# A change to a kernel

A Trainium2 kernel in Tile. Each change is traced through the code before it is run; then its result is given, and at the end why.

## The inputs

From the reference program:

~~~python
D_MODEL = 1024
BATCH = 1
SEQ = 512
DEPTH = 1
D_FF = 2816
RMS_EPS = 1e-6
N_DIR = 2
D_HYENA = 512
HYENA_ORDER = 2
HYENA_BANDS = 16
HYENA_EMB = 2 * HYENA_BANDS + 1
HYENA_FFN = 64
HYENA_MIN_DECAY = abs(math.log(1e-2)) / 1.5
HYENA_MAX_DECAY = abs(math.log(1e-2)) / 0.3
FILTER_EPS = 1e-6
D_RWKV = 512
RWKV_HEAD = 64
RWKV_HEADS = D_RWKV // RWKV_HEAD
DECAY_LORA = 64
AAA_LORA = 64
GATE_LORA = 160
GN_EPS = 64e-5
N_HY_IN = 3 * D_HYENA
N_RW_IN = 3 * D_RWKV + N_DIR * (DECAY_LORA + AAA_LORA) + GATE_LORA
N_GATE = 2 * D_MODEL
N_IN = N_HY_IN + N_RW_IN + N_GATE
DEPTH_2 = 2
N_A = DEPTH_2 // 2
N_B = DEPTH_2 - N_A
A_HEADS = 8
A_QK_DIM = D_MODEL // 2 // A_HEADS
A_V_DIM = D_MODEL // A_HEADS
A_QK_W = A_HEADS * A_QK_DIM
A_V_W = A_HEADS * A_V_DIM
A_IN_WIDTH = 2 * A_QK_W + A_V_W + 2 * A_HEADS + A_V_W
A_CHUNK = 128
B_HEADS = 8
B_Q_LORA = 384
B_KV_LORA = 256
B_NOPE = 128
B_ROPE = 64
B_V = 128
B_QBLOCK = 128
ROPE_THETA = 10000.0
D_FF_2 = 4 * D_MODEL
EPS = 1e-6
def setup_inputs(seed=0):
    out = dict(first_inputs(seed))
    for name, value in second_inputs(seed + 1).items():
        if name != "x":
            out[name + "_2"] = value
    return out
def setup_inputs(seed=0):
    import zlib
    import numpy as np
    out = dict(_drawn_inputs(seed))
    spreads = {}
    factors = {'rw_w2': 3.657,
     'rw_k_k': 5.124,
     'rw_k_a': 3.487,
     'rw_ln_w': 4.85,
     'rw_ln_b': 8.0,
     'ffn2_norm': 3.066,
     'norm_g_2': 3.071,
     'a_head_g_2': 8.0,
     'kv_ada_b_2': 3.66,
     'kv_norm_g_2': 8.0,
     'kv_latent_g_2': 8.0,
     'b_q_latent_g_2': 8.0}
    for name, (base, spread) in spreads.items():
        noise = np.random.default_rng([zlib.crc32(name.encode()), seed]).standard_normal(out[name].shape)
        drawn = base * np.exp(spread * noise) if base else spread * noise
        out[name] = __import__('jax').numpy.asarray(drawn.astype(out[name].dtype))
    for name, factor in factors.items():
        out[name] = (out[name] * factor).astype(out[name].dtype)
    return out
~~~

## The kernel

This version passes the check below. Parts that the changes do not touch are left out, as marked.

~~~python
import math
from contextlib import ExitStack
import numpy as np
import concourse.bacc as bacc
import concourse.bass as bass
import concourse.tile as tile
from concourse import mybir
from concourse.bass_utils import run_bass_kernel_spmd
F32 = mybir.dt.float32
F32R = mybir.dt.float32r
I32 = mybir.dt.int32
AF = mybir.ActivationFunctionType
ALU = mybir.AluOpType
AX = mybir.AxisListType
PSUM = bass.MemoryType.PSUM
DRAM = bass.MemoryType.DRAM
EXP_HALF = math.exp(-0.5)
TWO_PI = 2.0 * math.pi
EVEN_ODD = np.concatenate([np.arange(0, 512, 2), np.arange(1, 512, 2)])
HALVES = (slice(0, 256), slice(256, 512))
_VECS = [
    ("g1", 8), ("gm", 8), ("g2", 8), ("gf", 8), ("hcw", 36), ("hcb", 12), ("mu", 32), ("a0", 8),
# ... lines 23 to 26 left out
_COL = {}
# ... lines 28 to 31 left out
N_COLS = _n
_CST = [
# ... lines 34 to 36 left out
_CS = {}
# ... lines 38 to 41 left out
N_CST = _n
N_EARLY = _CS["inv"]
def _columns(v):
    v = np.asarray(v).reshape(-1)
    pad = -len(v) % 128
    if pad:
        v = np.concatenate([v, np.zeros(pad, v.dtype)])
    return v.reshape(-1, 128).T
def _pad_cols(w, n):
    return np.concatenate([w, np.zeros(w.shape[:-1] + (n - w.shape[-1],), w.dtype)], axis=-1)
def _blocks(w):
    k, m = w.shape
    return np.ascontiguousarray(w.reshape(k // 128, 128, m // 128, 128).transpose(2, 1, 0, 3))
def _flat(w):
    b = _blocks(w)
    return np.ascontiguousarray(b.transpose(1, 0, 2, 3).reshape(128, -1, 128))
def _wide(w):
    k, m = w.shape
    return np.ascontiguousarray(w.reshape(k // 256, 2, 128, m // 512, 512).transpose(3, 0, 2, 1, 4))
def _constants():
    c = np.zeros((128, N_CST), np.float64)
    def put(name, v):
        v = np.asarray(v)
        c[: v.shape[0], _CS[name]: _CS[name] + v.shape[1]] = v
# ... lines 66 to 77 left out
    put("inv", np.tile((10000.0 ** (-np.arange(32) / 32.0))[:, None], (4, 1)))
# ... lines 79 to 125 left out
    kb = f["kv_w_b_2"].reshape(256, 8, 2, 128)
# ... lines 127 to 140 left out
        g1=f["ffn1_norm"], gm=f["mix_norm"], g2=f["ffn2_norm"], gf=f["final_norm"], hcw=f["hy_conv_w"],
# ... lines 142 to 150 left out
class _Pool:
    def __init__(s, K, name, side):
        s.K = K
        s.cm = K.tc.tile_pool(name=name, bufs=1, side=side, reuse_waits="tile")
        s.pool = s.cm.__enter__()
    def t(s, tag, bufs=1, dt=F32, shape=(128, 512)):
        s.K.n += 1
        return s.pool.tile(list(shape), dt, name=f"{tag}{s.K.n}", tag=tag, bufs=bufs)
    def pair(s, tag, bufs=1):
        t = s.t(tag, bufs, F32R, (128, 2, 512))
        return t[:, 0, :], t[:, 1, :]
    def load(s, tag, bufs, src, rows=128):
        t = s.t(tag, bufs)
        s.K.nc.sync.dma_start(t[0:rows, :], src)
        return t
    def close(s):
        s.cm.__exit__(None, None, None)
def _run(steps):
    for _ in steps:
        pass
def _step(side, n):
    for _ in range(n):
        next(side, None)
class _Kernel:
    NRAW, NW, NHOLD, NMM, NSM = 3, 3, 5, 4, 4
    def __init__(s, tc, nc, a, ctx):
        s.tc, s.nc, s.a, s.n = tc, nc, a, 0
        s.cp = ctx.enter_context(tc.tile_pool(name="const", bufs=1))
        s.pp = ctx.enter_context(tc.tile_pool(name="ps", bufs=1, space=PSUM))
        s.dp = ctx.enter_context(tc.tile_pool(name="dr", bufs=1, space=DRAM))
# ... lines 181 to 189 left out
    def mm(s):
        s.n += 1
        return s.pp.tile([128, 512], F32, name=f"mm{s.n}", tag="mm", bufs=s.NMM)
    def sm(s):
        s.n += 1
        return s.pp.tile([128, 512], F32, name=f"sm{s.n}", tag="sm", bufs=s.NSM)
    def const(s, shape, dt=F32):
        s.n += 1
        return s.cp.tile(list(shape), dt, name=f"c{s.n}")
    def dram(s, shape, dt=F32):
        s.n += 1
        return s.dp.tile(list(shape), dt, name=f"d{s.n}")
    def pool(s, name, side="left"):
        return _Pool(s, name, side)
    def col(s, name, k=0):
        o = _COL[name] + k
        return s.cols[:, o:o + 1]
    def cs(s, name, lo=0, hi=None):
        w, o, c = dict(_CST)[name], _CS[name], s.cst
        if o >= N_EARLY:
            o, c = o - N_EARLY, s.cst2
        return c[:, o + lo:o + (w if hi is None else hi)]
    def late(s, X):
        s.cst2 = X.t("cst2", shape=(128, N_CST - N_EARLY))
        s.nc.scalar.dma_start(s.cst2[:, :], s.a["cst"][:, N_EARLY:])
    def wload(s, ap, hold=False):
        nc = s.nc
        k = ap.shape[1]
        raw = s.wp.t("wr", s.NRAW, F32, (128, 8, 128))
        hi, lo = [(s.hp if hold else s.wp).t(n, s.NHOLD if hold else s.NW, F32R, (128, 8, 128)) for n in ("wh", "wl")]
        nc.sync.dma_start(raw[:, 0:k, :], ap)
        nc.scalar.copy(hi[:, 0:k, :], raw[:, 0:k, :])
        nc.vector.tensor_tensor(lo[:, 0:k, :], raw[:, 0:k, :], hi[:, 0:k, :].bitcast(F32), ALU.subtract)
        return hi, lo
    def split(s, src, pair, scale=None):
        nc = s.nc
        hi, lo = pair
        if scale is None:
            nc.scalar.copy(hi, src)
            nc.vector.tensor_tensor(lo, src, hi.bitcast(F32), ALU.subtract)
        else:
            nc.scalar.activation(hi, src, AF.Copy, scale=scale)
            nc.vector.scalar_tensor_tensor(lo, src, scale, hi.bitcast(F32), ALU.mult, ALU.subtract)
        return pair
    def mac(s, ps, w, x, start, stop):
        nc = s.nc
        (whi, wlo), (xhi, xlo) = w, x
        nc.tensor.matmul(ps, whi, xhi, start=start, stop=False)
        nc.tensor.matmul(ps, whi, xlo, start=False, stop=False)
        nc.tensor.matmul(ps, wlo, xhi, start=False, stop=stop)
    def linear(s, ps, ap, xs):
        n = ap.shape[1]
        parts = -(-n // 8)
        step = -(-n // parts)
        ws = [s.wload(ap[:, i:min(i + step, n)]) for i in range(0, n, step)]
        for k in range(n):
            hi, lo = ws[k // step]
            s.mac(ps, (hi[:, k % step, :], lo[:, k % step, :]), xs[k], k == 0, k == n - 1)
    def columns(s, blocks, xs, put):
        for m, ap in enumerate(blocks):
            ps = s.mm()
            s.linear(ps[:, :], ap, xs)
            put(m, slice(0, 512), ps[:, :])
    def weights(s):
        s.n += 1
        s.gp = s.pool(f"xg{s.n}", "right")
        s.xg, s.rg = [s.gp.pair("xg", 8) for _ in range(8)], s.gp.t("rg")
        s.wp = s.pool(f"w{s.n}", "right")
    def unweights(s):
        s.wp.close()
        s.gp.close()
    def hold(s, side="right"):
        s.n += 1
        s.hp = s.pool(f"hold{s.n}", side)
    def unhold(s):
        s.hp.close()
    def project(s, blocks, xs, put, then):
        ws = []
        for ts in HALVES:
            for m, ap in enumerate(blocks):
                if len(ws) == m:
                    ws.append(s.wload(ap, m < s.NHOLD))
                ps, (hi, lo) = s.mm(), ws[m]
                for k in range(len(xs)):
                    s.mac(ps[:, ts], (hi[:, k, :], lo[:, k, :]), [z[:, ts] for z in xs[k]], k == 0, k == len(xs) - 1)
                put(m, ts, ps[:, ts])
            then(ts)
    def lead(s, blocks, xs, hold=True, between=None):
        ws = [s.wload(ap, hold) for ap in blocks]
        ps = [s.mm() if hold and i < s.NMM else s.sm() for i in range(len(blocks))]
        for ts in HALVES:
            for k in range(len(xs)):
                for (hi, lo), p in zip(ws, ps):
                    s.mac(p[:, ts], (hi[:, k, :], lo[:, k, :]), [z[:, ts] for z in xs[k]], k == 0, k == len(xs) - 1)
            if between and ts == HALVES[0]:
                between()
        return ps
    def flat(s, ap):
        n, w = ap.shape[1], None
        for i in range(n):
            if i % 8 == 0:
                w = s.wload(ap[:, i:min(i + 8, n)])
            yield w[0][:, i % 8, :], w[1][:, i % 8, :]
# ... lines 293 to 308 left out
    def rstd(s, P, acc, n, eps=0, ones=None, tag="rs"):
        nc = s.nc
        ps = s.sm()
        nc.tensor.matmul(ps[:, :], s.ones[:, :] if ones is None else ones, acc[:, :], start=True, stop=True)
        r = P.t(tag)
        nc.scalar.activation(r[:, :], ps[:, :], AF.Sqrt, scale=1.0 / n, bias=s.eps[:, eps:eps + 1])
        nc.vector.reciprocal(r[:, :], r[:, :])
        return r
    def sumsq(s, P, acc, src, tag="sq"):
        nc = s.nc
        sq = P.t(tag, 2)
        nc.scalar.activation(sq[:, :], src, AF.Square)
        if acc is not None:
            nc.gpsimd.tensor_tensor(sq[:, :], acc[:, :], sq[:, :], ALU.add)
        return sq
# ... lines 324 to 334 left out
        ps = s.sm()
# ... lines 336 to 340 left out
    def prep(s, P, x, gname):
        def half(ts):
            for k in range(8):
                s.split(x[k][:, ts], [z[:, ts] for z in s.xg[k]], s.col(gname, k))
            _run(s.squares(P, x, ts, 1024, s.rg[:, ts]))
        return half
    def normed(s, P, x, gname):
        nc, rs = s.nc, s.rg
        def half(ts):
            _run(s.squares(P, x, ts, 1024, rs[:, ts]))
            for k in range(8):
                t = P.t("g2", 3, shape=(128, 256))
                nc.vector.scalar_tensor_tensor(t[:, :], x[k][:, ts], s.col(gname, k), rs[:, ts], ALU.mult, ALU.mult)
                s.split(t[:, :], [z[:, ts] for z in s.xg[k]])
        return half
    def shifted(s, P, x, rs, mods, ts):
        nc = s.nc
        for k in range(8):
            t = P.t("g2", 3, shape=(128, 256))
            sc, sh = mods[0][:, k:k + 1], mods[1][:, k:k + 1]
            hi, lo = [z[:, ts] for z in s.xg[k]]
            nc.vector.scalar_tensor_tensor(t[:, :], x[k][:, ts], sc, rs[:, ts], ALU.mult, ALU.mult)
            nc.scalar.activation(hi, t[:, :], AF.Identity, bias=sh)
            nc.vector.scalar_tensor_tensor(lo, t[:, :], sh, hi.bitcast(F32), ALU.add, ALU.subtract)
    def modulated(s, P, x, mods):
        rs = P.t("rs", 2)
        def half(ts):
            _run(s.squares(P, x, ts, 1024, rs[:, ts]))
            s.shifted(P, x, rs, mods, ts)
        return rs, half
    def residual(s, P, x, y, gcol, ts):
        nc = s.nc
        rs = P.t("rs", 2)
        _run(s.squares(P, y, ts, 1024, rs[:, ts]))
        for k in range(8):
            t = P.t("g2", 3, shape=(128, 256))
            nc.vector.scalar_tensor_tensor(t[:, :], y[k][:, ts], gcol[:, k:k + 1], rs[:, ts], ALU.mult, ALU.mult)
            (nc.vector, nc.gpsimd)[k % 3 == 0].tensor_tensor(x[k][:, ts], x[k][:, ts], t[:, :], ALU.add)
    def mlp(s, X, x, l, gcol, follow, beside=None):
        nc, a = s.nc, s.a
        hs = s.xg
        first = s.lead([a["mlp1"][l, f] for f in range(5)], hs)
        s.unhold()
        P = s.pool(f"mlp{l}")
        y = [P.t("y", 8) for _ in range(8)]
        side = iter(beside() if beside else ())
        for q in range(4):
            h = []
            for f in range(8 * q, 8 * q + 8):
                if f < len(first):
                    ps = first[f]
                else:
                    ps = s.mm()
                    s.linear(ps[:, :], a["mlp1"][l, f], hs)
                t = P.t("r", 3)
                nc.scalar.activation(t[:, :], ps[:, :], AF.Relu)
                nc.gpsimd.tensor_tensor(t[:, :], t[:, :], t[:, :], ALU.mult)
                h.append(s.split(t[:, :], P.pair("h", 8)))
                _step(side, 2 if f > 7 else 0)
            def put(m, ts, ps):
                if q == 0:
                    nc.scalar.copy(y[m][:, ts], ps)
                else:
                    nc.vector.tensor_tensor(y[m][:, ts], y[m][:, ts], ps, ALU.add)
                _step(side, 2)
# ... lines 406 to 413 left out
                def then(ts):
                    s.residual(X, x, y, gcol, ts)
                    after(ts)
# ... lines 417 to 419 left out
    def ffn(s, X, x, wgu, wdn, follow, beside=None, rate=2, first=None, groups=(8, 7, 7)):
        nc, xg, rs = s.nc, s.xg, s.rg
        f0, first = 0, first or s.lead([wgu[f, j] for f in range(2) for j in range(2)], xg)
        s.unhold()
        P = s.pool("ffn")
        side = iter(beside() if beside else ())
        for n in groups:
            h = []
            for f in range(f0, f0 + n):
                if 2 * f < len(first):
                    pg, pu = first[2 * f:2 * f + 2]
                else:
                    pg, pu = s.mm(), s.mm()
                    s.linear(pg[:, :], wgu[f, 0], xg)
                    s.linear(pu[:, :], wgu[f, 1], xg)
                t1, t2 = P.t("g", 2), P.t("up", 2)
                nc.vector.tensor_tensor(t1[:, :], pg[:, :], rs[:, :], ALU.mult)
                nc.scalar.activation(t1[:, :], t1[:, :], AF.Silu)
                nc.vector.tensor_tensor(t2[:, :], pu[:, :], rs[:, :], ALU.mult)
                nc.gpsimd.tensor_tensor(t1[:, :], t1[:, :], t2[:, :], ALU.mult)
                h.append(s.split(t1[:, :], P.pair("h", max(groups))))
                _step(side, rate if f > 5 else 0)
            def put(m, ts, ps):
                nc.vector.scalar_tensor_tensor(x[m][:, ts], ps, 0.5, x[m][:, ts], ALU.mult, ALU.add)
                _step(side, rate)
# ... lines 445 to 456 left out
def _reduce(K, ang, n):
    nc = K.nc
    big = 12582912.0
    nc.vector.tensor_scalar(n, ang, 1.0 / TWO_PI, big, ALU.mult, ALU.add)
    nc.vector.tensor_scalar(n, n, big, None, ALU.subtract)
    c1 = 6.28125
    c2 = float((np.array([TWO_PI - c1], np.float32).view(np.uint32) & np.uint32(0xFFFFF000)).view(np.float32)[0])
    c3 = float(np.float32(TWO_PI - c1 - c2))
    for c in (c1, c2, c3):
        nc.vector.scalar_tensor_tensor(ang, n, -c, ang, ALU.mult, ALU.add)
def _sin(K, ang):
    lim = 3.1415925
    K.nc.vector.tensor_scalar(ang, ang, lim, -lim, ALU.min, ALU.max)
    K.nc.scalar.activation(ang, ang, AF.Sin)
def _dft(K, P, j, shape, width=1536):
    raw = P.t("kt", shape=(128, width))[:, 0:1024]
    K.nc.sync.dma_start(raw, K.a["dft"][j])
    pair = [P.t(f"dft{j}", 2, F32R, (128, 1024)) for _ in range(2)]
    K.split(raw, [t[:, :] for t in pair])
    return [t.rearrange("p (k n) -> p k n", k=shape) for t in pair]
def _filters(K, kd):
    nc, a = K.nc, K.a
    P = K.pool("filters", "right")
# ... lines 480 to 484 left out
    ps = K.sm()
    nc.tensor.matmul(ps[0:64, :], w12[0:34, 0:64], feats[0:34, :], start=True, stop=True)
    nc.vector.tensor_scalar(h1[0:64, :], ps[0:64, :], K.col("fr")[0:64, :], None, ALU.mult)
    sn = P.t("f1")
# ... lines 489 to 491 left out
    ps = K.sm()
# ... lines 493 to 498 left out
    c0, s0 = [_dft(K, P, j, 4) for j in (2, 3)]
    for o in range(2):
        for hf in range(2):
# ... lines 502 to 540 left out
            for f in range(2):
                eo = []
                for e in range(2):
                    ps = K.sm()
                    for ri, mat in enumerate((c0, s0)):
                        for m in range(2):
                            K.mac(ps[:, 256 * ri:256 * ri + 256], [z[:, 2 * e + m, 128 * f:128 * f + 128] for z in mat],
                                  pq[2 * (2 * e + m) + ri], m == 0, m == 1)
                    eo.append(ps)
                od, kt = P.t("od"), P.t("kt", shape=(128, 1536)).rearrange("p (j r c) -> p j r c", j=2, r=3)
                nc.scalar.copy(od[:, :], eo[1][:, :])
                for j, op in enumerate((ALU.add, ALU.subtract)):
                    nc.vector.tensor_tensor(kt[:, j, 0:2, :], eo[0].rearrange("p (r c) -> p r c", r=2),
                                            od.rearrange("p (r c) -> p r c", r=2), op)
                    nc.vector.tensor_tensor(kt[:, j, 0:2, :], kt[:, j, 0:2, :], rn.to_broadcast([128, 2, 256]), ALU.mult)
                nc.gpsimd.tensor_tensor(kt[:, :, 0, :], kt[:, :, 0, :], db.to_broadcast([128, 2, 256]), ALU.add)
                nc.gpsimd.tensor_copy(kt[:, :, 2, :], kt[:, :, 0, :])
                nc.sync.dma_start(kd[o, hf, f], kt)
                yield
    P.close()
def _win_rest(K, P, ud, gd):
    nc, a = K.nc, K.a
    for m in range(12):
        ps = K.mm()
        K.linear(ps[:, :], a["w_in"][16 + m], K.xg)
        u = P.t("u", 2)
        nc.scalar.activation(u[:, :], ps[:, :], AF.Identity, scale=K.col("hcw", 12 + m), bias=K.col("hcb", m))
        nc.vector.scalar_tensor_tensor(u[:, 1:512], ps[:, 0:511], K.col("hcw", m), u[:, 1:512], ALU.mult, ALU.add)
        nc.vector.scalar_tensor_tensor(u[:, 0:511], ps[:, 1:512], K.col("hcw", 24 + m), u[:, 0:511], ALU.mult, ALU.add)
        nc.sync.dma_start(ud[m], u[:, :])
    for m in range(16):
        ps = K.mm()
        K.linear(ps[:, :], a["w_in"][28 + m], K.xg)
        u = P.t("u", 2)
        nc.scalar.activation(u[:, :], ps[:, :], AF.Sigmoid)
        nc.sync.dma_start(gd[m], u[:, :])
def _hyena(K, P, mats, ud, kd, yd):
    nc = K.nc
    cm, sn, ci = mats
    si = _dft(K, P, 5, 2)
    def pair(tag, bufs):
        t = P.t(tag, bufs, F32R, (128, 2, 256))
        return t[:, 0, :], t[:, 1, :]
    def tok(src):
        for tt in range(4):
            ps = K.mm()
            o = 256 * (tt % 2) + tt // 2
            for p in range(2):
                nc.tensor.transpose(ps[:, 128 * p:128 * p + 128], src[p][:, o:o + 255:2], K.cs("ident"))
            yield tt, ps[:, 0:256]
    def spectrum(o, hf, zt):
        out = []
        for f in range(2):
            kt = P.t("kt", shape=(128, 1536))
            nc.sync.dma_start(kt[:, :], kd[o, hf, f])
            kt = kt.rearrange("p (j c) -> p j c", j=2)
            eo = []
            for e in range(2):
                ps = K.mm()
                for ri, mat in enumerate((cm, sn)):
                    for k in range(2):
                        K.mac(ps[:, 256 * ri:256 * ri + 256], [z[:, 2 * e + k, 128 * f:128 * f + 128] for z in mat],
                              zt[2 * e + k], k == 0, k == 1)
                eo.append(ps)
            od = P.t("od")
            nc.scalar.copy(od[:, :], eo[1][:, :])
            ys = []
            for j, op in enumerate((ALU.add, ALU.subtract)):
                v, ms = P.t("v", 2), [P.t("m", 2) for _ in range(2)]
                nc.vector.tensor_tensor(v[:, :], eo[0][:, :], od[:, :], op)
                for r, m in enumerate(ms):
                    nc.vector.tensor_tensor(
                        m[:, :], v[:, :], kt[:, j, 256 * r:256 * r + 512], ALU.mult)
                for r, m in enumerate(ms):
                    nc.vector.tensor_tensor(v[:, 256 * r:256 * r + 256], m[:, 0:256], m[:, 256:512],
                                            ALU.add if r else ALU.subtract)
                ys.append(v)
            ab = []
            for op in (ALU.add, ALU.subtract):
                t = P.t("m", 2)
                nc.vector.tensor_tensor(t[:, :], ys[0][:, :], ys[1][:, :], op)
                ab.append(K.split(t[:, :], P.pair("ab", 8)))
            out.append(ab)
        return out
    def channels(hf):
        zt = [K.split(ps, pair("zt", 6)) for _, ps in tok([P.load("ut", 2, ud[8 + 2 * hf + p]) for p in range(2)])]
        ab = spectrum(0, hf, zt)
        yield
        zt = []
        for tt, pt in tok([P.load("ut", 2, ud[2 * hf + p]) for p in range(2)]):
            x1t = P.t("x1t", 4, shape=(128, 256))
            nc.scalar.copy(x1t[:, :], pt)
            ps = K.mm()[:, 0:256]
            for f in range(2):
                for ri, mat in enumerate((ci, si)):
                    K.mac(ps, [z[:, f, 128 * tt:128 * tt + 128] for z in mat],
                          [z[:, 256 * ri:256 * ri + 256] for z in ab[f][tt // 2]], f + ri == 0, f + ri == 2)
            nc.vector.tensor_tensor(x1t[:, :], ps, x1t[:, :], ALU.mult)
            zt.append(K.split(x1t[:, :], pair("zt", 6)))
        yield
        ab = spectrum(1, hf, zt)
        yield
        for p in range(2):
            x2 = P.load("ut", 2, ud[4 + 2 * hf + p])
            ps = K.mm()
            for e in range(2):
                for f in range(2):
                    for ri, mat in enumerate((ci, si)):
                        o = 256 * ri + 128 * p
                        K.mac(ps[:, 256 * e:256 * e + 256], [z[:, o:o + 128] for z in ab[f][e]],
                              [z[:, f, 256 * e:256 * e + 256] for z in mat], f + ri == 0, f + ri == 2)
            z = P.t("v", 2)
            for e in range(2):
                nc.vector.tensor_tensor(z[:, e:512:2], ps[:, 256 * e:256 * e + 256], x2[:, e:512:2], ALU.mult)
            nc.sync.dma_start(yd[2 * hf + p], z[:, :])
    steps = [channels(hf) for hf in range(2)]
    for _ in range(4):
        for z in steps:
            next(z, None)
def _c8(x):
    return x.rearrange("p (c t) -> p c t", c=8)
def _rwkv_in(K, P1, F, first, order, rd, sd):
    nc, a = K.nc, K.a
    c0 = F.t("c0", shape=(128, 16))
    o = _COL["mu"]
    nc.vector.tensor_tensor(c0[:, :], K.cols[:, o:o + 16], K.cols[:, o + 16:o + 32], ALU.add)
    nc.vector.tensor_scalar(c0[:, :], c0[:, :], -1.0, 1.0, ALU.mult, ALU.add)
    tdad = {}
    for i, m in enumerate(order):
        if i < len(first):
            ps = first[i]
        else:
            ps = K.mm()
            K.linear(ps[:, :], a["w_in"][m], K.xg)
        u = F.t(f"tdad{m}") if m in (12, 13) else P1.t("u", 2)
        nc.scalar.activation(u[:, :], ps[:, :], AF.Copy, scale=c0[:, m:m + 1])
        nc.vector.scalar_tensor_tensor(u[:, 1:512], ps[:, 0:511], K.col("mu", m), u[:, 1:512], ALU.mult, ALU.add)
        nc.vector.scalar_tensor_tensor(u[:, 0:511], ps[:, 1:512], K.col("mu", 16 + m), u[:, 0:511], ALU.mult, ALU.add)
        if m == 12:
            nc.scalar.activation(u[:, :], u[:, :], AF.Tanh)
        if m in (12, 13):
            tdad[m] = u
        elif m >= 14:
            nc.scalar.activation(u[:, :], u[:, :], AF.Sigmoid)
            nc.sync.dma_start(sd[m - 14], u[:, :])
        else:
            nc.sync.dma_start(rd[m], u[:, :])
        if 4 <= m < 8:
            kk, sq = F.t("e1"), F.t("e2")
            nc.scalar.activation(kk[:, :], u[:, :], AF.Copy, scale=K.col("kk", m - 4))
            nc.gpsimd.tensor_tensor(sq[:, :], kk[:, :], kk[:, :], ALU.mult)
            ps = K.sm()
            nc.tensor.matmul(ps[:, :], K.cs("blk"), sq[:, :], start=True, stop=True)
            nc.vector.tensor_scalar(sq[:, :], ps[:, :], 1e-24, None, ALU.max)
            nc.scalar.activation(sq[:, :], sq[:, :], AF.Sqrt)
            nc.vector.reciprocal(sq[:, :], sq[:, :])
            nc.vector.tensor_tensor(kk[:, :], kk[:, :], sq[:, :], ALU.mult)
            nc.sync.dma_start(rd[12 + m], kk[:, :])
    return tdad[12], tdad[13]
class _Dir:
    def __init__(s, d):
        s.d = d
        s.order = list(range(8)) if d == 0 else list(range(7, -1, -1))
        s.b1, b2 = (0, 1) if d == 0 else (1, 0)
        s.r1, s.r2 = slice(32 * s.b1, 32 * s.b1 + 32), slice(32 * b2, 32 * b2 + 32)
def _rwkv_front(K, P, F, D, td, ad, rd, kdd):
    nc, a, d = K.nc, K.a, D.d
    w2, a2 = F.load("w2", 1, a["rw2"]), F.load("a2", 1, a["ra2"])
    omka = F.t("omka", shape=(128, 4))
    nc.vector.tensor_scalar(omka[:, :], K.cols[:, _COL["ka"]:_COL["ka"] + 4], -1.0, 1.0, ALU.mult, ALU.add)
    w0b = F.load("w0b", 1, a["rw0"][d:d + 1, :].to_broadcast([128, 512]))
    D.ar, D.bk, D.pc = [], [], P.t("pc", 2, shape=(128, 32))
    D.ga, D.gr = [], []
    dm = K.dram([2, 64, 32, 32])
    D.qd, D.td1 = K.dram([2, 64, 32, 32]), K.dram([64, 32, 32])
    for p in range(4):
        r, k, kk = [F.load(n, 1, rd[j + p])[:, :] for n, j in (("lr", 0), ("lk", 4), ("lkk", 16))]
        ps = K.sm()
        for tt in range(4):
            nc.tensor.matmul(ps[:, 128 * tt:128 * tt + 128], td[64 * d:64 * d + 64, 128 * tt:128 * tt + 128],
                             w2[64 * d:64 * d + 64, 128 * p:128 * p + 128], start=True, stop=True)
        sgm = F.t("e2", shape=(128, 4, 128))
        nc.vector.tensor_tensor(sgm[:, :, :], ps.rearrange("p (t c) -> p t c", t=4),
                                w0b[:, 128 * p:128 * p + 128].unsqueeze(1).to_broadcast([128, 4, 128]), ALU.add)
        nc.scalar.activation(sgm[:, :, :], sgm[:, :, :], AF.Sigmoid)
        pa = K.sm()
        nc.tensor.matmul(pa[:, :], a2[64 * d:64 * d + 64, 128 * p:128 * p + 128],
                         ad[64 * d:64 * d + 64, :], start=True, stop=True)
        av, t = F.t("av"), F.t("e1")
        nc.scalar.activation(av[:, :], pa[:, :], AF.Sigmoid, bias=K.col("a0", 4 * d + p))
        nc.vector.tensor_scalar(t[:, :], av[:, :], K.col("ka", p), omka[:, p:p + 1], ALU.mult, ALU.add)
        nc.vector.tensor_tensor(k, t[:, :], k, ALU.mult)
        nc.sync.dma_start(kdd[d, p], k)
        nc.gpsimd.tensor_tensor(av[:, :], av[:, :], kk, ALU.mult)
        li = K.sm()
        for tt in range(4):
            nc.tensor.matmul(li[:, 128 * tt:128 * tt + 128], sgm[:, tt, :],
                             K.cs("tri", 128 * d, 128 * d + 128), start=True, stop=True)
        e1, e2 = F.t("e1"), F.t("e2")
        nc.scalar.activation(e1[:, :], li[:, :], AF.Exp, scale=-EXP_HALF)
        nc.scalar.activation(e2[:, :], li[:, :], AF.Exp, scale=EXP_HALF)
        A, B = P.t("ar", 4, shape=(128, 8, 2, 64)), P.t("bk", 4, shape=(128, 8, 2, 64))
        t0, t1, te = (slice(1, 64), slice(0, 63), slice(0, 1)) if d == 0 else (slice(0, 63), slice(1, 64), slice(63, 64))
        nc.vector.tensor_tensor(A[:, :, 0, t0], _c8(e1[:, :])[:, :, t1], _c8(kk)[:, :, t0], ALU.mult)
        nc.gpsimd.tensor_copy(A[:, :, 0, te], _c8(kk)[:, :, te])
        nc.gpsimd.tensor_tensor(A[:, :, 1, :], _c8(e1[:, :]), _c8(r), ALU.mult)
        nc.vector.tensor_tensor(B[:, :, 0, :], _c8(e2[:, :]), _c8(av[:, :]), ALU.mult)
        nc.vector.tensor_tensor(B[:, :, 1, :], _c8(e2[:, :]), _c8(k), ALU.mult)
        nc.gpsimd.tensor_copy(D.pc[:, 8 * p:8 * p + 8], _c8(e1[:, :])[:, :, 63 if d == 0 else 0])
        D.ar.append(A)
        D.bk.append(B)
        ga, gr = P.t("ga", 4, shape=(128, 16, 64)), P.t("gr", 4, shape=(128, 16, 64))
        for c2 in range(2):
            for hh in range(2):
                hs = slice(64 * hh, 64 * hh + 64)
                ps = K.sm()
# ... lines 757 to 762 left out
                for g, n, o in ((ga, "mab", 0), (gr, "mrb", 64)):
                    nc.vector.tensor_tensor(g[:, us, :], pv[:, :, o:o + 64], K.cs(n, 64 * d, 64 * d + 64)
                                            .unsqueeze(1).to_broadcast([128, 4, 64]), ALU.mult)
        D.ga.append(ga)
        D.gr.append(gr)
        for b in range(2):
            nc.sync.dma_start(dm[b, 16 * p:16 * p + 16].rearrange("u s t -> s u t"),
                              ga[32 * b:32 * b + 32, :, 32 * b:32 * b + 32])
    X, TT, tmp = [P.t(n, i, shape=(128, 32, 32)) for n, i in (("vt", 4), ("vt", 4), ("qs", 1))]
    nc.sync.dma_start(X[:, :, :], dm.rearrange("b u s t -> (b u) s t"))
    nc.gpsimd.memset(TT[:, :, :], 0.0)
    nc.gpsimd.memset(TT.rearrange("p j t -> p (j t)")[:, 0:1024:33], 1.0)
    for n in range(31):
        s = n if d == 0 else 31 - n
# ... lines 777 to 785 left out
    nc.sync.dma_start(D.td1[:, :, :], T1[rows])
def _rwkv_back(K, P, D, rd, y0):
    nc, a, d, r1, r2 = K.nc, K.a, D.d, D.r1, D.r2
    vts, bts = [], []
# ... lines 790 to 802 left out
        ps = K.sm()
# ... lines 804 to 806 left out
        ps = K.sm()
# ... lines 808 to 810 left out
        vt = P.t("vt", 4, shape=(128, 16, 64))
        for h2 in range(2):
            us = slice(8 * h2, 8 * h2 + 8)
            def u8(x):
                return x.rearrange("p (u t) -> p u t", u=8)
# ... lines 816 to 858 left out
    for n, c in enumerate(D.order[:-1]):
        for p in range(4):
            ps = K.sm()
            for hh in range(2):
# ... lines 863 to 865 left out
                if n:
                    nc.tensor.matmul(ps[hs, 0:64], D.ar[p][hs, c, 0, :], st[p][n][hs, :], start=False, stop=True)
            z = P.t(f"st{p}", 7, shape=(128, 64))
            nc.vector.tensor_scalar(z[:, :], ps[:, 0:64], D.pc[:, 8 * p + c:8 * p + c + 1], None, ALU.mult)
            st[p].append(z)
    for p in range(4):
        ps = K.sm()
        for n, c in enumerate(D.order):
            for hh in range(2):
# ... lines 875 to 877 left out
                if n:
                    nc.tensor.matmul(ps[hs, 64 * c:64 * c + 64], st[p][n][hs, :], D.ar[p][hs, c, 1, :],
                                     start=False, stop=True)
        y = P.t("t1")
        if d == 0:
            nc.scalar.copy(y[:, :], ps[:, :])
            nc.sync.dma_start(y0[p], y[:, :])
        else:
            nc.sync.dma_start(y[:, :], y0[p])
            nc.vector.tensor_tensor(y[:, :], y[:, :], ps[:, :], ALU.add)
        yield p, y
def _rwkv_bonus(K, F, p, rd, sd, kdd, bd):
    nc, a = K.nc, K.a
    k0, k1, r, v = [F.load(n, 1, z) for n, z in (("av", kdd[0, p]), ("e2", kdd[1, p]), ("lr", rd[p]), ("lk", rd[8 + p]))]
    nc.gpsimd.tensor_tensor(k0[:, :], k0[:, :], k1[:, :], ALU.add)
    nc.gpsimd.tensor_tensor(k0[:, :], k0[:, :], r[:, :], ALU.mult)
    br = F.t("br", shape=(128, 128))
    nc.gpsimd.tensor_scalar(br[:, :], K.cs("blk"), K.col("rk", p), None, ALU.mult)
    ps = K.sm()
    nc.tensor.matmul(ps[:, :], br[:, :], k0[:, :], start=True, stop=True)
    nc.vector.tensor_tensor(k1[:, :], ps[:, :], v[:, :], ALU.mult)
    nc.sync.dma_start(bd[0, p], k1[:, :])
    if p == 0:
        F.gate = [F.load(n, 1, z, h) for n, z, h in (
            ("w2", sd[0], 128), ("a2", sd[1], 128), ("w0b", a["rg2"][0:128], 128), ("lkk", a["rg2"][128:160], 32))]
    s0, s1, g0, g1 = F.gate
    ps = K.sm()
    nc.tensor.matmul(ps[:, :], g0[:, 128 * p:128 * p + 128], s0[:, :], start=True, stop=False)
    nc.tensor.matmul(ps[:, :], g1[0:32, 128 * p:128 * p + 128], s1[0:32, :], start=False, stop=True)
    gate = F.t("e1")
    nc.scalar.copy(gate[:, :], ps[:, :])
    nc.sync.dma_start(bd[1, p], gate[:, :])
def _rwkv_tail(K, T, p, y, bd):
    nc = K.nc
    bonus, gate = T.load("bonus", 2, bd[0, p]), T.load("gate", 2, bd[1, p])
    ps = K.sm()
    nc.tensor.matmul(ps[:, :], K.cs("blk"), y[:, :], start=True, stop=True)
    z, sq = T.t("z", 2), T.t("sq", 2)
    nc.vector.scalar_tensor_tensor(z[:, :], ps[:, :], -1.0 / 64, y[:, :], ALU.mult, ALU.add)
    nc.scalar.activation(sq[:, :], z[:, :], AF.Square)
    ps, r = K.sm(), T.t("rv", 2, shape=(128, 8))
    for j in range(4):
        nc.tensor.matmul(ps[:, 2 * j:2 * j + 2], sq[:, 128 * j:128 * j + 128], K.cs("blk")[:, 0:128:64], start=True, stop=True)
    nc.scalar.activation(r[:, :], ps[:, 0:8], AF.Sqrt, scale=1.0 / 64, bias=K.eps[:, 1:2])
    nc.vector.reciprocal(r[:, :], r[:, :])
    ps = K.sm()
    for j in range(4):
        for h in range(2):
            nc.tensor.matmul(ps[64 * h:64 * h + 64, 128 * j:128 * j + 128],
                             r[:, 2 * j + h:2 * j + h + 1].to_broadcast([128, 64]), K.cs("ident"), start=True, stop=True)
    nc.vector.tensor_tensor(z[:, :], z[:, :], ps[:, :], ALU.mult)
    nc.scalar.activation(z[:, :], z[:, :], AF.Identity, scale=K.col("lnw", p), bias=K.col("lnb", p))
    nc.gpsimd.tensor_tensor(z[:, :], z[:, :], bonus[:, :], ALU.add)
    nc.vector.tensor_tensor(z[:, :], z[:, :], gate[:, :], ALU.mult)
    K.split(z[:, :], K.xg[4 + p])
def _mixer(K, xd, kd):
    nc, a = K.nc, K.a
    gd, ud, yh, y0, rd, sd = [K.dram([n, 128, 512]) for n in (16, 12, 4, 4, 20, 2)]
    kdd, bd = K.dram([2, 4, 128, 512]), K.dram([2, 4, 128, 512])
    order = (12, 13, 4, 0, 8, 5, 1, 9, 6, 2, 10, 7, 3, 11, 14, 15)
    first = K.lead([a["w_in"][m] for m in order[:5]], K.xg)
    K.unhold()
    P1, R, F = K.pool("win", "right"), K.pool("rwkv"), K.pool("front")
    low = _rwkv_in(K, P1, F, first, order, rd, sd)
    fwd, bwd = _Dir(0), _Dir(1)
    _rwkv_front(K, R, F, fwd, *low, rd, kdd)
    for _ in _rwkv_back(K, R, fwd, rd, y0):
        pass
    _rwkv_front(K, R, F, bwd, *low, rd, kdd)
    for p in range(4):
        _rwkv_bonus(K, F, p, rd, sd, kdd, bd)
    F.close()
    D = K.pool("dft")
    mats = [_dft(K, D, j, n, 1024) for j, n in ((0, 4), (1, 4), (4, 2))]
    _win_rest(K, P1, ud, gd)
    P1.close()
    K.unweights()
    C = K.pool("conv", "right")
    _hyena(K, C, mats, ud, kd, yh)
    C.close()
    D.close()
    T = K.pool("tail")
    K.weights()
    M1 = K.pool("merge1", "right")
    for p in range(4):
        K.split(M1.load("g", 8, yh[p])[:, :], K.xg[p])
    for p, y in _rwkv_back(K, R, bwd, rd, y0):
        _rwkv_tail(K, T, p, y, bd)
    def gated(P, j, m, name, bufs):
        g = P.load("g", bufs, gd[8 * j + m])
        ps = K.mm()
        K.linear(ps[:, :], a[name][m], K.xg[4 * j:4 * j + 4])
        nc.vector.tensor_tensor(g[:, :], g[:, :], ps[:, :], ALU.mult)
        return g
    hy = [gated(M1, 0, m, "hy_out", 8) for m in range(8)]
    T.close()
    R.close()
    X = K.pool("x")
    K.hold("left")
    M = K.pool("merge2")
    x = [X.load("x", 8, xd[k]) for k in range(8)]
    merged = []
    for m in range(8):
        g = gated(M, 1, m, "rw_out", 3)
        nc.vector.tensor_tensor(g[:, :], g[:, :], hy[m][:, :], ALU.add)
        merged.append(K.split(g[:, :], K.xg[m] if m < 4 else M.pair("merged", 4)))
    M1.close()
    def put(m, ts, ps):
        nc.vector.tensor_tensor(x[m][:, ts], x[m][:, ts], ps, ALU.add)
    half = K.prep(X, x, "g2")
    K.project([a["w_out"][m] for m in range(8)], merged, put, half)
    M.close()
    return x, X
def _rotary(K, Y, P):
    nc = K.nc
    K.sin, K.cos = Y.t("sin"), Y.t("cos")
# ... lines 994 to 1004 left out
def _ada(K, X, mods, layer, Y=None):
    nc, a = K.nc, K.a
    P = K.pool(f"ada{layer}", "right")
# ... lines 1008 to 1011 left out
    rd = K.dram([4 * groups, 512])
# ... lines 1013 to 1028 left out
        ps = K.sm()
# ... lines 1030 to 1043 left out
    def part(i):
        return raw[:, 8 * i:8 * i + 8]
    def times(x, g, plus):
        t = X.t("modc", 9, shape=(128, 8))
        nc.vector.scalar_tensor_tensor(t[:, :], x, plus, K.cols[:, g:g + 8], ALU.add, ALU.mult)
        return t
# ... lines 1050 to 1054 left out
def _mlstm(K, X, x, gcol, follow):
    nc, a = K.nc, K.a
    hs = K.xg
    first = K.lead([a["aw_g"][0]] + [a["aw_qk"][m] for m in range(4)], hs)
    K.unhold()
    P = K.pool("mlstm")
    ps = first[0]
# ... lines 1062 to 1113 left out
    vt = [P.t("v", 4, shape=(128, 8, 129)) for _ in range(4)]
    for t in range(4):
        nc.gpsimd.memset(vt[t][:, :, 128:129], 1.0)
    for n, t, ps in K.wide(a["aw_v"], hs):
# ... lines 1118 to 1120 left out
        ps = K.mm()
# ... lines 1122 to 1181 left out
def _out(K, X, x, w, gcol, follow):
    P = K.pool("out")
    y = [P.t("y", 8) for _ in range(8)]
    K.hold()
    def put(m, ts, ps):
        K.nc.scalar.copy(y[m][:, ts], ps)
    out, after = follow()
    def then(ts):
        K.residual(X, x, y, gcol, ts)
        after(ts)
    K.project([w[m] for m in range(8)], K.xg, put, then)
    P.close()
    return out
def _mla(K, X, x, rs, mods, gcol, follow):
# ... lines 1196 to 1200 left out
    P = K.pool("mla")
    def rotate(pa, pb, out):
        t = P.t("pe", 3)
        nc.vector.tensor_tensor(out, pa, K.cos[:, :], ALU.mult)
        nc.vector.tensor_tensor(t[:, :], pb, K.sin[:, :], ALU.mult)
        nc.gpsimd.tensor_tensor(out, out, t[:, :], ALU.add)
    def latent(products, gname, out):
        n, cs, rs = len(products), [], P.t("rl")
        for ps in products:
# ... lines 1210 to 1222 left out
    kr = P.t("kr")
# ... lines 1224 to 1232 left out
        ps = K.mm()
# ... lines 1234 to 1240 left out
    vt = [P.t("v", 4, shape=(128, 1024)) for _ in range(4)]
    for n, t, ps in K.wide(a["kv_v"], ckv):
# ... lines 1243 to 1245 left out
        ps = K.mm()
# ... lines 1247 to 1253 left out
        ps = K.mm()
# ... lines 1255 to 1294 left out
        ps = K.sm()
# ... lines 1296 to 1302 left out
def _program(tc, nc, a, out):
    with ExitStack() as ctx:
        K = _Kernel(tc, nc, a, ctx)
        mods = []
        K.weights()
        F = K.pool("x1")
# ... lines 1309 to 1321 left out
        first = [K.mm() for _ in ws]
# ... lines 1323 to 1327 left out
        def mixer():
            xd, half = K.dram([8, 128, 512]), K.normed(F, x, "gm")
            def after(ts):
                half(ts)
                for k in range(8):
                    nc.sync.dma_start(xd[k, :, ts], x[k][:, ts])
            return xd, after
        kd = K.dram([2, 2, 2, 128, 1536])
# ... lines 1336 to 1339 left out
        def layer0():
            rs, half = K.modulated(X, x, mods[0])
            rf = X.t("rs", 2)
            def after(ts):
                _run(K.squares(X, x, ts, 1024, rf[:, ts]))
                for k in range(8):
                    nc.vector.scalar_tensor_tensor(x[k][:, ts], x[k][:, ts], K.col("gf", k), rf[:, ts], ALU.mult, ALU.mult)
                half(ts)
            return rs, after
        def layer1():
            return K.modulated(X, x, mods[2])
        def end():
            def after(ts):
                for k in range(8):
                    nc.sync.dma_start(out[k, :, ts], x[k][:, ts])
            return None, after
        K.ffn(X, x, a["ffn2_gu"], a["ffn2_dn"], layer0, lambda: _ada(K, X, mods, 0))
        _mlstm(K, X, x, mods[0][2], lambda: K.modulated(X, x, mods[0][3:5]))
        Y = K.pool("rotary")
# ... lines 1359 to 1365 left out
def kernel(**inputs):
    a = _arrays(inputs)
    nc = bacc.Bacc("TRN2", target_bir_lowering=False, num_devices=1)
    aps = {k: nc.dram_tensor(k, v.shape, mybir.dt.from_np(v.dtype), kind="ExternalInput").ap() for k, v in a.items()}
    out = nc.dram_tensor("out", (8, 128, 512), F32, kind="ExternalOutput").ap()
    with tile.TileContext(nc) as tc:
        _program(tc, nc, aps, out)
    r = run_bass_kernel_spmd(nc, [a], core_ids=[0])
    y = np.asarray(r.results[0]["out"]).reshape(1024, 512)
    return np.ascontiguousarray(y.T)[None]
~~~

## The check

Each version is built for the chip and then run in the instruction-level simulator with its race detector on. The run must end, and the outputs must be finite and agree with the reference within bounds. A version can fail by a data race, a semaphore race, a deadlock, NaN or inf, wrong values, a read of memory that it has not written, or a refusal by the build. The simulator fills memory that was never written with NaN and refuses most reads of bytes that still belong to an earlier tile. Tile gives a tile its slot at its first write; tiles of one tag take their slots in the order in which the code first writes them, while other ready work may be reordered; a deadlock over slots is found when the kernel is built.

## Change 1, to the kernel above

~~~diff
--- before.py
+++ after.py
@@ -1,3 +1,4 @@
+import itertools
 import math
 from contextlib import ExitStack
 import numpy as np
@@ -390,7 +391,7 @@
                 if f < len(first):
                     ps = first[f]
                 else:
-                    ps = s.mm()
+                    ps = s.sm() if f == len(first) else s.mm()
                     s.linear(ps[:, :], a["mlp1"][l, f], hs)
                 t = P.t("r", 3)
                 nc.scalar.activation(t[:, :], ps[:, :], AF.Relu)
@@ -429,7 +430,7 @@
                 if 2 * f < len(first):
                     pg, pu = first[2 * f:2 * f + 2]
                 else:
-                    pg, pu = s.mm(), s.mm()
+                    pg, pu = [s.sm() if 2 * f == len(first) else s.mm() for _ in range(2)]
                     s.linear(pg[:, :], wgu[f, 0], xg)
                     s.linear(pu[:, :], wgu[f, 1], xg)
                 t1, t2 = P.t("g", 2), P.t("up", 2)
@@ -574,12 +575,13 @@
         u = P.t("u", 2)
         nc.scalar.activation(u[:, :], ps[:, :], AF.Sigmoid)
         nc.sync.dma_start(gd[m], u[:, :])
-def _hyena(K, P, mats, ud, kd, yd):
+def _hyena(K, P, D, mats, ud, kd, yd):
     nc = K.nc
-    cm, sn, ci = mats
-    si = _dft(K, P, 5, 2)
-    def pair(tag, bufs):
-        t = P.t(tag, bufs, F32R, (128, 2, 256))
+    cm, sn = mats
+    ring = itertools.cycle([(D, 4)] * 4 + [(P, 2)] * 2)
+    def zpair():
+        Q, bufs = next(ring)
+        t = Q.t("zt", bufs, F32R, (128, 2, 256))
         return t[:, 0, :], t[:, 1, :]
     def tok(src):
         for tt in range(4):
@@ -622,11 +624,18 @@
                 ab.append(K.split(t[:, :], P.pair("ab", 8)))
             out.append(ab)
         return out
+    def values(hf):
+        u = D.t("kt", shape=(128, 1024)).rearrange("p (h t) -> p h t", h=2)
+        for p in range(2):
+            nc.sync.dma_start(u[:, p, :], ud[8 + 2 * hf + p])
+        return [u[:, p, :] for p in range(2)]
     def channels(hf):
-        zt = [K.split(ps, pair("zt", 6)) for _, ps in tok([P.load("ut", 2, ud[8 + 2 * hf + p]) for p in range(2)])]
+        zt = [K.split(ps, zpair()) for _, ps in tok(values(hf))]
+        if hf == 0:
+            mats.extend(_dft(K, P, j, 2) for j in (4, 5))
         ab = spectrum(0, hf, zt)
         yield
-        zt = []
+        zt, (ci, si) = [], mats[2:]
         for tt, pt in tok([P.load("ut", 2, ud[2 * hf + p]) for p in range(2)]):
             x1t = P.t("x1t", 4, shape=(128, 256))
             nc.scalar.copy(x1t[:, :], pt)
@@ -636,7 +645,7 @@
                     K.mac(ps, [z[:, f, 128 * tt:128 * tt + 128] for z in mat],
                           [z[:, 256 * ri:256 * ri + 256] for z in ab[f][tt // 2]], f + ri == 0, f + ri == 2)
             nc.vector.tensor_tensor(x1t[:, :], ps, x1t[:, :], ALU.mult)
-            zt.append(K.split(x1t[:, :], pair("zt", 6)))
+            zt.append(K.split(x1t[:, :], zpair()))
         yield
         ab = spectrum(1, hf, zt)
         yield
@@ -703,7 +712,7 @@
         s.order = list(range(8)) if d == 0 else list(range(7, -1, -1))
         s.b1, b2 = (0, 1) if d == 0 else (1, 0)
         s.r1, s.r2 = slice(32 * s.b1, 32 * s.b1 + 32), slice(32 * b2, 32 * b2 + 32)
-def _rwkv_front(K, P, F, D, td, ad, rd, kdd):
+def _rwkv_front(K, P, F, D, td, ad, rd, kd):
     nc, a, d = K.nc, K.a, D.d
     w2, a2 = F.load("w2", 1, a["rw2"]), F.load("a2", 1, a["ra2"])
     omka = F.t("omka", shape=(128, 4))
@@ -730,7 +739,8 @@
         nc.scalar.activation(av[:, :], pa[:, :], AF.Sigmoid, bias=K.col("a0", 4 * d + p))
         nc.vector.tensor_scalar(t[:, :], av[:, :], K.col("ka", p), omka[:, p:p + 1], ALU.mult, ALU.add)
         nc.vector.tensor_tensor(k, t[:, :], k, ALU.mult)
-        nc.sync.dma_start(kdd[d, p], k)
+        if d == 0:
+            nc.sync.dma_start(kd[p], k)
         nc.gpsimd.tensor_tensor(av[:, :], av[:, :], kk, ALU.mult)
         li = K.sm()
         for tt in range(4):
@@ -747,6 +757,11 @@
         nc.vector.tensor_tensor(B[:, :, 0, :], _c8(e2[:, :]), _c8(av[:, :]), ALU.mult)
         nc.vector.tensor_tensor(B[:, :, 1, :], _c8(e2[:, :]), _c8(k), ALU.mult)
         nc.gpsimd.tensor_copy(D.pc[:, 8 * p:8 * p + 8], _c8(e1[:, :])[:, :, 63 if d == 0 else 0])
+        if d:
+            kr = F.load("kr", 1, kd[p])
+            nc.gpsimd.tensor_tensor(kr[:, :], kr[:, :], k, ALU.add)
+            nc.gpsimd.tensor_tensor(kr[:, :], kr[:, :], r, ALU.mult)
+            nc.sync.dma_start(kd[p], kr[:, :])
         D.ar.append(A)
         D.bk.append(B)
         ga, gr = P.t("ga", 4, shape=(128, 16, 64)), P.t("gr", 4, shape=(128, 16, 64))
@@ -886,40 +901,31 @@
             nc.sync.dma_start(y[:, :], y0[p])
             nc.vector.tensor_tensor(y[:, :], y[:, :], ps[:, :], ALU.add)
         yield p, y
-def _rwkv_bonus(K, F, p, rd, sd, kdd, bd):
+def _rwkv_tail(K, T, p, y, rd, sd, kd):
     nc, a = K.nc, K.a
-    k0, k1, r, v = [F.load(n, 1, z) for n, z in (("av", kdd[0, p]), ("e2", kdd[1, p]), ("lr", rd[p]), ("lk", rd[8 + p]))]
-    nc.gpsimd.tensor_tensor(k0[:, :], k0[:, :], k1[:, :], ALU.add)
-    nc.gpsimd.tensor_tensor(k0[:, :], k0[:, :], r[:, :], ALU.mult)
-    br = F.t("br", shape=(128, 128))
+    if p == 0:
+        T.gate = [T.load(n, 1, z, h) for n, z, h in (
+            ("s0", sd[0], 128), ("s1", sd[1, 0:32], 32), ("g0", a["rg2"][0:128], 128), ("g1", a["rg2"][128:160], 32))]
+    s0, s1, g0, g1 = T.gate
+    kr, v = T.load("krt", 1, kd[p]), T.load("vt", 1, rd[8 + p])
+    br = T.t("br", 1, shape=(128, 128))
     nc.gpsimd.tensor_scalar(br[:, :], K.cs("blk"), K.col("rk", p), None, ALU.mult)
     ps = K.sm()
-    nc.tensor.matmul(ps[:, :], br[:, :], k0[:, :], start=True, stop=True)
-    nc.vector.tensor_tensor(k1[:, :], ps[:, :], v[:, :], ALU.mult)
-    nc.sync.dma_start(bd[0, p], k1[:, :])
-    if p == 0:
-        F.gate = [F.load(n, 1, z, h) for n, z, h in (
-            ("w2", sd[0], 128), ("a2", sd[1], 128), ("w0b", a["rg2"][0:128], 128), ("lkk", a["rg2"][128:160], 32))]
-    s0, s1, g0, g1 = F.gate
-    ps = K.sm()
-    nc.tensor.matmul(ps[:, :], g0[:, 128 * p:128 * p + 128], s0[:, :], start=True, stop=False)
-    nc.tensor.matmul(ps[:, :], g1[0:32, 128 * p:128 * p + 128], s1[0:32, :], start=False, stop=True)
-    gate = F.t("e1")
-    nc.scalar.copy(gate[:, :], ps[:, :])
-    nc.sync.dma_start(bd[1, p], gate[:, :])
-def _rwkv_tail(K, T, p, y, bd):
-    nc = K.nc
-    bonus, gate = T.load("bonus", 2, bd[0, p]), T.load("gate", 2, bd[1, p])
-    ps = K.sm()
     nc.tensor.matmul(ps[:, :], K.cs("blk"), y[:, :], start=True, stop=True)
-    z, sq = T.t("z", 2), T.t("sq", 2)
+    z, sq = T.t("z", 2), T.t("sq")
     nc.vector.scalar_tensor_tensor(z[:, :], ps[:, :], -1.0 / 64, y[:, :], ALU.mult, ALU.add)
     nc.scalar.activation(sq[:, :], z[:, :], AF.Square)
+    ps = K.sm()
+    nc.tensor.matmul(ps[:, :], br[:, :], kr[:, :], start=True, stop=True)
+    nc.vector.tensor_tensor(v[:, :], ps[:, :], v[:, :], ALU.mult)
     ps, r = K.sm(), T.t("rv", 2, shape=(128, 8))
     for j in range(4):
         nc.tensor.matmul(ps[:, 2 * j:2 * j + 2], sq[:, 128 * j:128 * j + 128], K.cs("blk")[:, 0:128:64], start=True, stop=True)
     nc.scalar.activation(r[:, :], ps[:, 0:8], AF.Sqrt, scale=1.0 / 64, bias=K.eps[:, 1:2])
     nc.vector.reciprocal(r[:, :], r[:, :])
+    gate = K.sm()
+    nc.tensor.matmul(gate[:, :], g0[:, 128 * p:128 * p + 128], s0[:, :], start=True, stop=False)
+    nc.tensor.matmul(gate[:, :], g1[0:32, 128 * p:128 * p + 128], s1[0:32, :], start=False, stop=True)
     ps = K.sm()
     for j in range(4):
         for h in range(2):
@@ -927,33 +933,30 @@
                              r[:, 2 * j + h:2 * j + h + 1].to_broadcast([128, 64]), K.cs("ident"), start=True, stop=True)
     nc.vector.tensor_tensor(z[:, :], z[:, :], ps[:, :], ALU.mult)
     nc.scalar.activation(z[:, :], z[:, :], AF.Identity, scale=K.col("lnw", p), bias=K.col("lnb", p))
-    nc.gpsimd.tensor_tensor(z[:, :], z[:, :], bonus[:, :], ALU.add)
+    nc.gpsimd.tensor_tensor(z[:, :], z[:, :], v[:, :], ALU.add)
     nc.vector.tensor_tensor(z[:, :], z[:, :], gate[:, :], ALU.mult)
     K.split(z[:, :], K.xg[4 + p])
 def _mixer(K, xd, kd):
     nc, a = K.nc, K.a
-    gd, ud, yh, y0, rd, sd = [K.dram([n, 128, 512]) for n in (16, 12, 4, 4, 20, 2)]
-    kdd, bd = K.dram([2, 4, 128, 512]), K.dram([2, 4, 128, 512])
+    gd, ud, yh, y0, rd, sd, kr = [K.dram([n, 128, 512]) for n in (16, 12, 4, 4, 20, 2, 4)]
     order = (12, 13, 4, 0, 8, 5, 1, 9, 6, 2, 10, 7, 3, 11, 14, 15)
     first = K.lead([a["w_in"][m] for m in order[:5]], K.xg)
     K.unhold()
     P1, R, F = K.pool("win", "right"), K.pool("rwkv"), K.pool("front")
     low = _rwkv_in(K, P1, F, first, order, rd, sd)
     fwd, bwd = _Dir(0), _Dir(1)
-    _rwkv_front(K, R, F, fwd, *low, rd, kdd)
+    _rwkv_front(K, R, F, fwd, *low, rd, kr)
     for _ in _rwkv_back(K, R, fwd, rd, y0):
         pass
-    _rwkv_front(K, R, F, bwd, *low, rd, kdd)
-    for p in range(4):
-        _rwkv_bonus(K, F, p, rd, sd, kdd, bd)
+    _rwkv_front(K, R, F, bwd, *low, rd, kr)
     F.close()
     D = K.pool("dft")
-    mats = [_dft(K, D, j, n, 1024) for j, n in ((0, 4), (1, 4), (4, 2))]
+    mats = [_dft(K, D, j, 4, 1024) for j in range(2)]
     _win_rest(K, P1, ud, gd)
     P1.close()
     K.unweights()
     C = K.pool("conv", "right")
-    _hyena(K, C, mats, ud, kd, yh)
+    _hyena(K, C, D, mats, ud, kd, yh)
     C.close()
     D.close()
     T = K.pool("tail")
@@ -961,14 +964,14 @@
     M1 = K.pool("merge1", "right")
     for p in range(4):
         K.split(M1.load("g", 8, yh[p])[:, :], K.xg[p])
-    for p, y in _rwkv_back(K, R, bwd, rd, y0):
-        _rwkv_tail(K, T, p, y, bd)
     def gated(P, j, m, name, bufs):
         g = P.load("g", bufs, gd[8 * j + m])
         ps = K.mm()
         K.linear(ps[:, :], a[name][m], K.xg[4 * j:4 * j + 4])
         nc.vector.tensor_tensor(g[:, :], g[:, :], ps[:, :], ALU.mult)
         return g
+    for p, y in _rwkv_back(K, R, bwd, rd, y0):
+        _rwkv_tail(K, T, p, y, rd, sd, kr)
     hy = [gated(M1, 0, m, "hy_out", 8) for m in range(8)]
     T.close()
     R.close()
~~~

### Trace

1. The hunks, in order.
 - `import itertools` is added.
 - `mlp`: the PSUM tile of `f == len(first)` moves from tag "mm" to "sm".
 - `ffn`: `pg` and `pu` of the first non-lead `f` move to "sm".
 - `_hyena`: takes `D`, `mats` starts with two entries, and "zt" is spread over pools D (4) and P (2).
 - `values` loads `u` into D's tag "kt". `channels` builds matrices 4 and 5 in P during its first step.
 - `_rwkv_front`: `kd[p]` (DRAM, 4 x 128 x 512) is written for d = 0, then read, combined and rewritten for d = 1 through F tag "kr".
 - `_rwkv_bonus` is removed; its work moves to `_rwkv_tail`, with T tags s0, s1, g0, g1, krt, vt, br, and `gate` kept in PSUM.
 - `_mixer`: the DRAM list, the calls and the position of `gated` change.

2. `mlp`: can the extra "sm" tile block? `lead` has five blocks: i = 0..3 take `mm`, i = 4 takes `sm`. At f = 5 the test `f == len(first)` holds, so one `sm` is written, read by the Relu and done. f = 6 returns to `mm`. `_step(side, 2 if f > 7 else 0)` starts no side work before that. Each tile's reader needs no later "sm" tile, so four slots cannot form a cycle.

3. `ffn`: with the default `first` of four, f = 0 and 1 use it; at f = 2, 4 == 4 and both come from `sm`. Their readers multiply by `rs`, which is `s.rg`, filled by the preceding `squares`. Does the side generator hold "sm" tiles at that time? It is stepped only for f > 5. A `first` passed by `_program` has unseen length, but `first[2 * f:2 * f + 2]` needs pairs, so it is even, and the branch takes two slots of four. Each vector multiply still has one PSUM input. Closed.

4. `_hyena` matrices. `cm, sn = mats` unpacks two entries, as `_mixer` now builds j = 0, 1 with shape 4 as before. In `channels(0)`, `mats.extend(_dft(K, P, j, 2) for j in (4, 5))` appends two [hi, lo] pairs. Step order is c0s0, c1s0, c0s1, c1s1, and so on; `zt, (ci, si) = [], mats[2:]` runs first in c0s1, when `mats` has four entries. `hf == 0` prevents a second extension. `ci` and `si` are generator locals, live until the last step. The old j = 4 used shape 2 as well. Tag "kt" in P is 1536 wide for `_dft` and for `spectrum`, so its one buffer serves raw 4, raw 5, then filter loads, each released by its split or multiplies.

5. The "zt" ring. Sixteen pairs are drawn. c0s0 takes 0-3: D, D, D, D. c1s0 takes 4-7: P, P, D, D. c0s1 takes 8-11: D, D, P, P. c1s1 takes 12-15: D, D, D, D. D's four slots see 0,1,2,3,6,7,8,9,12..15; P's two see 4,5,10,11. So draw i replaces draw i-6, as with six buffers of one tag. Does draw 6 wait on something later? Draw 0 is last read in `spectrum(0, 0, zt)`, written before c1s0. Draws 8-11 replace 2-5: 2 and 3 are c0's, 4 and 5 are read by c1's `spectrum(0, 1, zt)`, also earlier. Draws 12-15 replace 6-9: 6 and 7 are read there too, while 8 and 9 are c0s1's.

6. Step 5 left 8 and 9 open: those are read by `spectrum(1, 0, zt)` in c0s2, which is after c1s1 in code. Is that a deadlock? Draws 14 and 15 would need them. c1s1's later splits then wait for c0s2's matmuls, written after c1s1. The old code had `pair("zt", 6)` with the same 16 draws, so the step order must be checked. After c0's second `yield` the loop goes to c1s1, and 8-11 are all live while 12-15 are drawn: eight live pairs against six slots.

7. That count disagrees with passing code and must be resolved. The loop is `for z in steps` inside `for _ in range(4)`, so `spectrum(1, 0)` is indeed written after c1s1. Tile orders first writes within one tag, and other ready work may be reordered. c0s2's reads of 8-11 depend on c0s1 and on tags kt, od, v, m, "ab" and "mm". Those need no tile of c1s1 except by tag order: "ab" has 8 buffers, four per spectrum; c0s2 draws 8-11 there, replacing c0s0's, which c0s1 finished reading. Tags v, m, od, kt are not drawn by c1s1. PSUM "mm" draws of c1s1 are written first in order: the transpose and the inverse product for draws 14 and 15. Their readers are the copy into x1t (four buffers) and the multiply. The multiply into x1t frees the product's bank, and the second product needs only banks. The last two x1t splits alone wait for a "zt" slot, and no "mm" tile waits on a split. So c0s2's products can be issued and free 8-11. The same draws wait on the same tiles in both versions, since i-6 is preserved. Closed by that identity and by the chain.

8. `values`. D's "kt" is 128 x 1024, the size `_dft(..., 1024)` used, bufs 1. `u` rearranged to [128, 2, 512] gets both rows p = 0, 1 by DMA before the transposes read `src[p][:, o:o + 255:2]`; offsets 0, 256, 1, 257 end within 512. c1's `u` waits for c0's four transposes, which are earlier. The "ut" tag just serves fewer loads.

9. Space in D and C. D loses dft4 (8 KiB) and gains zt 4 x 2 KiB. C gains dft4 (8 KiB) and drops zt from 12 to 4 KiB. Both totals are unchanged.

10. `_rwkv_front`. For d = 0, `kd[p]` receives the modified `k`. For d = 1, `kr` loads it, adds the modified `k`, multiplies by `r`, and stores back. All four p of d = 0 are stored before d = 1 begins, and the DRAM tile is tracked, so load, store and the later `krt` load are ordered. `r` and `k` still hold lr and lk: between them only reads occur. GpSimd operands are SBUF. The value is (k0 + k1) * r, as the removed helper computed.

11. `_rwkv_tail`. `s1` takes `sd[1, 0:32]` and 32 rows; `g1` takes 32 rows; the matmul reads `[0:32]` of both. `v` is `rd[8 + p]`, stored for m = 8..11. br times kr, then times `v`, equals the old bonus. "sm" draws per p in the tail: y-sum, bonus, rv, gate, broadcast; the fifth replaces the first, already read into `z`. `gate` is read after the broadcast product, and the next p's draws reuse its slot only after that read. Each accumulation group has its own bank. `z * gate` has one PSUM input; GpSimd adds only `z` and `v` in SBUF.

12. Space in F and T. F gains kr 2 KiB and loses br 0.5 KiB. T goes from bonus 4, gate 4, z 4, sq 4 KiB to 8 + 2 + 2 + 0.5 + 4 + 2, about 2.5 KiB more. R's tags in `_rwkv_back` are partly left out, so no total can be formed.

13. Leftovers: moving `gated` only moves a definition; `bd`, `kdd` and `pair` have no remaining printed reader.

14. No printed line gives a fault. The riskiest access is draws 14 and 15 of "zt", closed by the preserved i-6 replacement. The open risk is T's 2.5 KiB, which would be a build refusal. The forecast is a pass.

Verdict before the run: it passes the check (chance of passing: 81 in 100).

### Result

The version passed the check.

## Why change 1 passed

A near version was refused by the build:

~~~text
ValueError: Not enough space for pool "dft" with 32 kb per partition, max_allocated=0 in MemoryType.SB. There was 30.90625 kb per partition left
  Pool allocated at kernel.py:155
  line 1373, in kernel: _program(tc, nc, aps, out)
  line 1305, in _program: with ExitStack() as ctx:
~~~

From that version to this one (the hunks that bear on the fault; 13 others are left out):

~~~diff
--- before.py
+++ after.py
@@ -578,6 +579,8 @@
     nc = K.nc
     cm, sn = mats
-    def pair(Q, tag, bufs):
-        t = Q.t(tag, bufs, F32R, (128, 2, 256))
+    ring = itertools.cycle([(D, 4)] * 4 + [(P, 2)] * 2)
+    def zpair():
+        Q, bufs = next(ring)
+        t = Q.t("zt", bufs, F32R, (128, 2, 256))
         return t[:, 0, :], t[:, 1, :]
     def tok(src):
@@ -622,6 +625,11 @@
             out.append(ab)
         return out
+    def values(hf):
+        u = D.t("kt", shape=(128, 1024)).rearrange("p (h t) -> p h t", h=2)
+        for p in range(2):
+            nc.sync.dma_start(u[:, p, :], ud[8 + 2 * hf + p])
+        return [u[:, p, :] for p in range(2)]
     def channels(hf):
-        zt = [K.split(ps, pair(D, "zt", 4)) for _, ps in tok([D.load("ut", 2, ud[8 + 2 * hf + p]) for p in range(2)])]
+        zt = [K.split(ps, zpair()) for _, ps in tok(values(hf))]
         if hf == 0:
             mats.extend(_dft(K, P, j, 2) for j in (4, 5))
~~~

The place that the message names is pool "dft" on the left side, which takes "zt" tiles while dropping matrix 4. In this version its tags are "kt" at 128 x 1024 fp32 (4 KiB), dft0 and dft1 (two 4 KiB tiles each, 16 KiB) and "zt" with four 2 KiB buffers (8 KiB): 28 KiB. The passing kernel also had 28 KiB: "kt" 4 plus three matrices of 8.

The line that holds it is `u = D.t("kt", shape=(128, 1024))`, which puts both channel loads in the buffer already used for raw matrices.

The near version instead wrote `D.load("ut", 2, ...)`, a new tag of two 2 KiB buffers in D. That makes 4 + 16 + 8 + 4 = 32 KiB, exactly the message's request, with 30.90625 KiB left. 28 KiB fits under that figure; the printed hunks change no pool that should be open at that point, so the space left is likely the same. The rule, that a pool must fit in the space left, comes from the message.

The ring also keeps pool "conv" level: four KiB of "zt" there instead of the starting kernel's 12, beside the added matrix 4. Whether the near version's "conv" would have fitted was not run.

On a chip. No chip run of this version is shown, and a pass in the simulator leaves that open.

The trace in hindsight. The forecast was right. Step 9 decided it: D swaps 8 KiB of matrix for 8 KiB of "zt" and is unchanged, while step 8 keeps the loads in "kt". The steps never totalled D, and step 14 ranked draws 14 and 15 as riskiest; the near run shows D's space was a risk too.

Step 8 is false in "c0's four transposes": `tok` makes two for each of four `tt`, so eight. Step 11 is false in "Each accumulation group has its own bank": the `rv` tile takes four single-matmul groups and the broadcast tile eight; only the two-matmul gate group matters, and it has its own tile.

Steps 3 and 12 rested partly on left-out lines. The pass settles T's added 2.5 KiB and the "zt" slot order of steps 6 and 7.

To carry over. When tiles move from one pool to another, add up the receiving pool's tags in bytes, and check whether a load that moves with them opens a new tag or reuses a buffer already counted.
